# A change to a kernel

A Trainium2 kernel in raw Bass. Each change is traced through the code before it is run; then its result is given, and at the end why.

## The inputs

From the reference program:

~~~python
D_MODEL = 1024
BATCH = 1
SEQ = 256
DEPTH = 1
CHUNK = 64
N_MEM = 256
HEAD_DIM = 64
D_MIX = D_MODEL
FOX_HEADS = D_MIX // 2 // HEAD_DIM
CHK_HEADS = D_MIX // 2 // HEAD_DIM
D_FOX = FOX_HEADS * HEAD_DIM
D_CHK = CHK_HEADS * HEAD_DIM
LEFT_CHUNKS = 8
BAND = (LEFT_CHUNKS + 1) * CHUNK
MAX_REL = 128
N_REL = 2 * MAX_REL + 1
Q_BLOCK = 128
MEM_HEADS = 4
MEM_HEAD_DIM = D_MODEL // MEM_HEADS
D_FF = 4 * D_MODEL
EPS = 1e-6
D_IN = 3 * D_FOX + FOX_HEADS + 3 * D_CHK
GDN_HEAD_K = 128
GDN_HEAD_V = 128
GDN_HEADS = D_MODEL // GDN_HEAD_V
GDN_CONV = 4
GDN_CHUNK = 64
GDN_QK_DIM = GDN_HEADS * GDN_HEAD_K
GDN_V_DIM = GDN_HEADS * GDN_HEAD_V
GDN_CONV_DIM = 2 * GDN_QK_DIM + GDN_V_DIM
ATT_HEAD_DIM = 128
ATT_HEADS = D_MODEL // ATT_HEAD_DIM
ATT_KV_HEADS = 2
ATT_Q_DIM = ATT_HEADS * ATT_HEAD_DIM
ATT_KV_DIM = ATT_KV_HEADS * ATT_HEAD_DIM
IDX_HEADS = 8
IDX_DIM = 64
TOPK_MAX = 256
ROPE_THETA = 500000.0
ROPE_FRACTION = 4
D_FF_2 = 4 * D_MODEL
_drawn_inputs = setup_inputs
def setup_inputs(seed=0):
    out = dict(first_inputs(seed))
    for name, value in second_inputs(seed + 1).items():
        if name != "x":
            out[name + "_2"] = value
    return out
def setup_inputs(seed=0):
    import zlib
    import numpy as np
    out = dict(_drawn_inputs(seed))
    spreads = {}
    factors = {'norm_mix_g_2': 6.238,
     'gdn_norm_g_2': 8.0,
     'q_norm_g_2': 23.12,
     'k_norm_g_2': 22.991,
     'norm_mlp_g_2': 15.334}
    for name, (base, spread) in spreads.items():
        noise = np.random.default_rng([zlib.crc32(name.encode()), seed]).standard_normal(out[name].shape)
        drawn = base * np.exp(spread * noise) if base else spread * noise
        out[name] = __import__('jax').numpy.asarray(drawn.astype(out[name].dtype))
    for name, factor in factors.items():
        out[name] = (out[name] * factor).astype(out[name].dtype)
    return out
~~~

## The kernel

This version passes the check below. Parts that the changes do not touch are left out, as marked.

~~~python
from contextlib import ExitStack
import numpy as np
import concourse.bass as bass
from concourse import mybir
F32 = mybir.dt.float32
F32R = mybir.dt.float32r
ALU = mybir.AluOpType
ACT = mybir.ActivationFunctionType
AX_X = mybir.AxisListType.X
P = 128
S = 256
NT = S // P
# ... lines 13 to 34 left out
BLOCK, FIRST = 32, 5
# ... lines 36 to 81 left out
def weight_units(w):
    units, of = [], {}
# ... lines 84 to 97 left out
        of[tag] = of.get(tag, []) + ids
# ... lines 99 to 120 left out
    group("ga", "A", "w_in_2", O_GA, D)
    group("gb", "A", "w_in_2", O_GB, D)
    group("out2", "A", "w_out_2", 0, D)
# ... lines 124 to 126 left out
    bank, uses = 0, [0] * 4
# ... lines 128 to 142 left out
    def wait(self, eng, sem, k=1):
# ... lines 144 to 146 left out
def build_program(nc, w, consts, small, rel, out):
    units, of = weight_units(w)
    NU = len(units)
    ctx = ExitStack()
    with ctx:
# ... lines 152 to 266 left out
        blk_a = sb("blk_a", [P, BLOCK, BLOCK], at=e2)
        e2.close()
        blk_u = junk[:].rearrange("p (k j) -> p k j", j=BLOCK)
# ... lines 270 to 317 left out
        back_mm, back_copied, dt_mm, dt_add, dt_done, kdec_done, ap_mm, ap_done = [sem(n) for n in (
            "back_mm", "back_copied", "dt_mm", "dt_add", "dt_done", "kdec_done", "ap_mm", "ap_done")]
        blk_zero, blk_out, blk_in, blk_done, blk_back, a_done, pa_done, pa_mm = [sem(n) for n in (
            "blk_zero", "blk_out", "blk_in", "blk_done", "blk_back", "a_done", "p_part_done", "p_part_mm")]
        um_in = [sem("um_in0"), sem("um_in1")]
# ... lines 323 to 359 left out
        def unit_mm(pe, u, hi, lo, fresh=None, parts=range(4)):
# ... lines 361 to 367 left out
            if q["before"] is not None and parts[0] == 0:
# ... lines 369 to 372 left out
            if q["form"] == "A":
                for kk in parts:
# ... lines 375 to 384 left out
            else:
                for part in parts:
# ... lines 387 to 396 left out
            if parts[-1] == 3:
# ... lines 398 to 430 left out
        def tile_mm(pe, u, t, hi, lo, fresh=None, parts=range(4)):
# ... lines 432 to 434 left out
            for kk in parts:
# ... lines 436 to 740 left out
        PAIRS = [of[tag][j] for tag, j in (("out", -2), ("mq", 0), ("mo", -2), ("ff1", 0), ("ff2", -2), ("akv", 0), ("out2", -2),
# ... lines 742 to 901 left out
        def hidden_act(act, tag):
            for j in range(16 + 2):
                if j in (4, 6):
# ... lines 905 to 907 left out
                    else:
                        for g in range(2):
                            wait_added(act, "out2", g, t)
# ... lines 911 to 1014 left out
        def both(ap, n=NT):
# ... lines 1016 to 1061 left out
        def rope(dve, v, t, parts):
            n = parts[0][2][0].shape[-1]
            heads = parts[-1][1]
            tmp = [rope_t[:, j, 0:heads * n].rearrange("p (h d) -> p h d", h=heads) for j in range(4)]
            for j, o in enumerate((0, n, n, 0)):
                for a, b, tables in parts:
# ... lines 1068 to 1254 left out
        def gate_act(act, tag, j):
            u = of[tag][j]
            act.wait_ge(unit_done, u + 1)
            base = {"z": 0, "ga": 4, "gb": 8}[tag] + (j // 2) * 2
            for t in range(NT):
                n = base + t
                if tag == "gb" or j > 1 and tag == "ga":
                    wait_read(act, u - 2)
                cs = slice((j // 2) * 512, (j // 2 + 1) * 512)
                act.activation(zg[:, t, cs] if tag == "z" else tanh_g[:, n % 2, :], acc[units[u]["banks"][t]][:], ACT.Tanh, scale=0.5).then_inc(gate_tanh, 1)
        def gate_dve(dve, tag, j):
# ... lines 1266 to 1268 left out
            base = {"z": 0, "ga": 4, "gb": 8}[tag] + 2 * g
            for t in range(NT):
# ... lines 1271 to 1275 left out
                elif tag == "ga":
# ... lines 1277 to 1361 left out
            for hh in range(4):
                ts = slice(n * P, (n + 1) * P)
                i = pe.matmul(aux[b][:, hh * P:(hh + 1) * P], sel_l[0:40, 4 * g + hh, ts], sel_r[0:40, ts], start=True, stop=True)
            i.then_inc(dt_mm, 1)
        def dt_dve(dve, b):
            n, g = b // 2, b % 2
            dve.wait_ge(dt_mm, b + 1)
            dve.tensor_tensor(DT[:, n, 4 * g:4 * g + 4, :], aux[b][:].rearrange("p (h s) -> p h s", h=4),
                              both(cst[:, C_DMASK:C_DMASK + P], 4), ALU.add).then_inc(dt_add, 1)
        def dt_act(act, b):
            n, g = b // 2, b % 2
            act.wait_ge(dt_add, b + 1)
            v = DT[:, n, 4 * g:4 * g + 4, :]
            act.activation(v, v, ACT.Exp).then_inc(dt_done, 1)
        def kdec_dve(dve):
            dve.wait_ge(dt_done, 2)
            dve.tensor_tensor(kdec[:], khat[:, 0], DT[:, 0, :, P - 1:P].broadcast_to([P, GH, GD]), ALU.mult).then_inc(kdec_done, 1)
            dve.wait_ge(kdec_done, 1)
        def ap_pe(pe, k, b):
            n, g = b // 2, b % 2
            pe.wait_ge(back_copied, 8 + 4 * k)
            for hh in range(4):
                h = 4 * g + hh
                i = pe.matmul(aux[b][:, hh * P:(hh + 1) * P], khT[:, n, h, :], kbqT[:, n, k, h, :], start=True, stop=True)
            i.then_inc((ap_mm, pa_mm)[k], 1)
        def ap_dve(dve, k, b):
            n, g = b // 2, b % 2
            dve.wait_ge((ap_mm, pa_mm)[k], b + 1)
            dve.wait_ge(dt_done, b + 1)
            hs = slice(4 * g, 4 * g + 4)
            dve.tensor_tensor(APT[:, k, n, hs, :], four(aux[b]), DT[:, n, hs, :], ALU.mult).then_inc((a_done, pa_done)[k], 1)
        def level(l):
            return both(cst[:, C_LEVEL + l * P:C_LEVEL + (l + 1) * P], 4)
        FREE = (0, 1) if units[of["gb"][2]]["banks"][0] else (2, 3)
        T_BANK = (aux[2], acc[FREE[0]])
        U_BANK = (aux[3], acc[FREE[1]])
        R_BANK = tuple(acc[(b + 2) % 4] for b in FREE)
        NLEV = LEVELS - FIRST
        def bt_event(n, l, g):
            return 2 * (NLEV * n + l - FIRST) + g + 1
        t_event = bt_event
        def y_event(n, l, g):
            return 2 * ((NLEV + 1) * n + l - FIRST + 1) + g + 1
        def u_event(n, l, g):
            return 2 * (NLEV * n + l - FIRST - 1) + g + 1
        PITCH = BLOCK * (P + 1)
        blk_dram = [nc.dram_tensor(name, (NT, GH, P // BLOCK, PITCH), F32, kind="Internal").ap() for name in ("blk_a_dram", "blk_u_dram")]
        def rows_dram(d, n):
            return d[n].rearrange("h b q -> h (b q)")[:, 0:P * P].rearrange("h (r c) -> r h c", c=P)
        def diagonal_dram(d):
            return d.rearrange("n h b q -> (n h b) q")[:, 0:BLOCK * P].rearrange("p (i c) -> p i c", c=P)[:, :, 0:BLOCK]
        def blocks_zero_sp(sp):
            sp.wait_ge(cst_in, 16)
            flat = blk_dram[1].rearrange("n h b q -> (n h b q)").rearrange("(p k f) -> p k f", p=P, k=16)
            sp.dma_start(flat, cst[:, C_ZERO:C_ZERO + P + 1].unsqueeze(1).broadcast_to([P, 16, P + 1])).then_inc(blk_zero, 16)
        def blocks_in_sp(sp):
            for n in range(NT):
                sp.wait_ge(a_done, 2 * (n + 1))
                sp.dma_start(rows_dram(blk_dram[0], n), APT[:, 0, n]).then_inc(blk_out, 16)
            sp.wait_ge(blk_out, 16 * NT)
            sp.wait_ge(back_mm, 12)
            for half in range(2):
                sp.dma_start(blk_a[half * HALF:(half + 1) * HALF], diagonal_dram(blk_dram[0])).then_inc(blk_in, 16)
        def blocks_out_sp(sp):
            sp.wait_ge(blk_zero, 16)
            sp.wait_ge(blk_done, 1)
            for half in range(2):
# ... lines 1429 to 1455 stand in the diff
                        pool.wait_ge(y_mm, y_event(n, l - 1, g))
# ... lines 1457 to 1462 stand in the diff
                i.then_inc(y_mm, 1)
        def inv_tr_pe(pe, n, l, g):
            pe.wait_ge(t_done, t_event(n, l - 1, g))
            for hh in range(4):
                i = pe.transpose(U_BANK[g][:, hh * P:(hh + 1) * P], Tm[:, g, hh, :], ident())
            i.then_inc(ut_mm, 1)
        def inv_pe(pe, n, between):
            for l in range(FIRST, LEVELS):
                for g in range(2):
                    pe.wait_ge(bt_done, bt_event(n, l, g))
                    if l == FIRST:
                        pe.wait_ge(y_copied, y_event(n, l - 1, g))
                    else:
                        pe.wait_ge(t_done, t_event(n, l - 1, g))
                    for hh in range(4):
                        i = pe.matmul(aux[g][:, hh * P:(hh + 1) * P], Bt[:, g, hh, :], Tm[:, g, hh, :], start=True, stop=True)
                    i.then_inc(y_mm, 1)
                    if l > FIRST:
                        inv_tr_pe(pe, n, l, g)
                between(2 * (l - FIRST))
                for g in range(2):
                    pe.wait_ge(y_copied, y_event(n, l, g))
                    if l > FIRST:
                        pe.wait_ge(u_copied, u_event(n, l, g))
                    if n == 0 and l == FIRST and g:
                        for b, count in released(of["gb"][1]):
                            pe.wait_ge(acc_free[b], count)
                    for hh in range(4):
                        i = pe.matmul(T_BANK[g][:, hh * P:(hh + 1) * P], Um[n][:, g, hh, :], Yb[:, g, hh, :], start=True, stop=True)
                    i.then_inc(ty_mm, 1)
                between(2 * (l - FIRST) + 1)
        def inv_act_u(act, n, l, g):
            act.wait_ge(ut_mm, u_event(n, l, g))
            act.activation(Um[n][:, g], four(U_BANK[g]), ACT.Copy).then_inc(u_copied, 1)
        def inv_act(act, n, after):
            for l in range(FIRST - 1, LEVELS):
                for g in range(2):
                    act.wait_ge(y_mm, y_event(n, l, g))
                    dst = Tm if l < FIRST else Yb
                    act.activation(dst[:, g], four(aux[g]), ACT.Copy).then_inc(y_copied, 1)
                    if l > FIRST:
                        inv_act_u(act, n, l, g)
                after(l)
        def inv_dve(dve, n, after):
            for l in range(FIRST, LEVELS):
                for g in range(2):
                    dve.wait_ge(ty_mm, t_event(n, l, g))
                    dve.tensor_tensor(Tm[:, g], Tm[:, g], four(T_BANK[g]), ALU.subtract).then_inc(t_done, 1)
                after(l)
        def heads(pe, bank, g, f):
            for hh in range(4):
                a, b = f(4 * g + hh, hh)
                i = pe.matmul(bank[:, hh * P:(hh + 1) * P], a, b, start=True, stop=True)
            return i
        def res_pe(pe, k):
            for g in range(2):
                if k == 0:
                    pe.wait_ge(u_copied, u_event(0, LEVELS, g))
                    heads(pe, R_BANK[g], g, lambda h, hh: (Um[0][:, g, hh, :], vb[:, 0, h, :])).then_inc(r_mm, 1)
                if k == 1:
                    pe.wait_ge(r_copied, g + 1)
                    heads(pe, R_BANK[g], g, lambda h, hh: (APT[:, 1, 0, h, :], vnew[:, h, :])).then_inc(r_mm, 1)
                if k == 2:
                    pe.wait_ge(kdec_done, 1)
                    pe.wait_ge(r_copied, 2 + g + 1)
                    heads(pe, R_BANK[g], g, lambda h, hh: (kdec[:, h, :], vnew[:, h, :])).then_inc(r_mm, 1)
                if k == 3:
# ... lines 1530 to 1574 left out
                act.wait_ge(r_copied, 2 + g + 1)
            else:
                act.wait_ge(o_done, g + 1)
            if 8 * n + 4 * g:
                act.wait_ge(o_ss, 8 * n + 4 * g)
            for hh in range(4):
                c = 52 + 8 * n + 4 * g + hh
                act.activation(junk[:, hh * P:(hh + 1) * P], vb[:, n, 4 * g + hh, :], ACT.Square,
                               accum_out=hsum[:, c:c + 1]).then_inc(o_ss, 1)
        def merge_pool(pool, n, g):
            c = 52 + 8 * n + 4 * g
            pool.wait_ge(o_ss, 8 * n + 4 * (g + 1))
            pool.tensor_scalar(hsum[:, c:c + 4], hsum[:, c:c + 4], 1.0 / GD, EPS, ALU.mult, ALU.add)
            pool.drain()
            pool.tensor_tensor(hrms[:, c:c + 4], hsum[:, c:c + 4], half[:, 0:4], ALU.pow).then_inc(o_rms, 1)
        def merge_dve(dve, n, g):
            dve.wait_ge(o_rms, 2 * n + g + 1)
            dve.drain()
            for hh in range(4):
                h = 4 * g + hh
                o, c = vb[:, n, h, :], 52 + 8 * n + h
                dve.scalar_tensor_tensor(o, o, hrms[:, c:c + 1], zg[:, n, h * GD:(h + 1) * GD], ALU.mult, ALU.mult)
            dve.drain()
            cs = slice(g * 512, (g + 1) * 512)
            dve.scalar_tensor_tensor(xn[:, n, cs], xn[:, n, cs], 0.5, vb[:, n, 4 * g:4 * g + 4, :].rearrange("p h d -> p (h d)"),
                                     ALU.mult, ALU.add).then_inc(merged_done, 1)
        def plain_add(dve, tag, g, tiles=range(NT)):
            for t in tiles:
                wait_piece(dve, tag, g, t)
                b, cs = units[half_unit(tag, g)]["banks"][t], slice(g * 512, (g + 1) * 512)
                if tag == "down":
                    dve.wait_ge(r2_done, NT + t + 1)
                    dve.scalar_tensor_tensor(x[:, t, cs], acc[b][:], r2_col("mlp2", t), x[:, t, cs], ALU.mult, ALU.add).then_inc(acc_free[b], 1)
                else:
                    dve.tensor_tensor(x[:, t, cs], x[:, t, cs], acc[b][:], ALU.add).then_inc(acc_free[b], 1)
        def wait_added(eng, tag, g, t):
            b, n = released(of[tag][(g + 1) * len(of[tag]) // 2 - 1])[t]
            eng.wait_ge(acc_free[b], n)
        GATES = [("z", j) for j in range(4)] + [("ga", j) for j in range(4)] + [("gb", j) for j in range(4)]
        def gate_pair(q):
            return GATES[q - 1] if q >= 6 and q % 2 == 0 else None
        TOPK_UNITS = [("qkv", 0), ("qkv", 1), ("z", 0), ("z", 1), ("qkv", 2), ("qkv", 3), ("z", 2), ("z", 3)]
        def dsa_parts(i):
            return [(4 + q // 4, q % 4) for q in range(3 * i, 3 * i + 3) if q < 6 * 4]
        block = ctx.enter_context(nc.Block())
        @block.sync
        def _(sp):
            xr = w["x"][0].rearrange("(t p) d -> p t d", p=P)
            for t in range(NT):
                sp.dma_start(x[:, t, :], xr[:, t, :]).then_inc(x_in, 16)
            sp.dma_start(cst[:, 0:P], consts[:, 0:P]).then_inc(id_in, 16)
            sp.dma_start(sm[:, 0:V_NARROW], small[:, 0:V_NARROW]).then_inc(gain_in, 16)
            gpos = {of["fk"][0]: ("g_mix_post", 0), of["mo"][0]: ("g_mem_post", 4), of["ff2"][0]: ("g_ff_post", 8)}
            for u in range(NU):
                if u == 2:
                    sp.dma_start(sm[:, V_NARROW:], small[:, V_NARROW:]).then_inc(small_in, 16)
                    sp.dma_start(cst[:, P:], consts[:, P:]).then_inc(cst_in, 16)
                if u == 3:
                    sp.dma_start(mem[:], w["mem"][0].rearrange("(t p) d -> p t d", p=P)).then_inc(mem_in, 16)
                if u == 5:
                    sp.dma_start(relb[:], rel).then_inc(rel_in, 16)
                if u in gpos:
                    name, n = gpos[u]
                    if n:
                        sp.wait_ge(x_done, n)
                    sp.dma_start(gpost[:], w[name].broadcast_to([P, D])).then_inc(gpost_in, 16)
                if u == of["ff2"][0]:
# ... lines 1642 to 1647 stand in the diff
                dst = w_raw[u % RAW_SLOTS][:].rearrange("p (c n) -> p c n", c=units[u]["src"].shape[1])
                sp.dma_start(dst, units[u]["src"]).then_inc(w_loaded[u % RAW_SLOTS], 16)
            for g in range(2):
                for t in range(NT):
                    wait_added(sp, "down", g, t)
                    cs = slice(g * 512, (g + 1) * 512)
                    sp.dma_start(out[t * P:(t + 1) * P, cs], x[:, t, cs]).then_inc(stored, 16)
            sp.wait_ge(stored, 16 * 2 * NT)
        @block.gpsimd
        def _(pool):
            pool.wait_ge(set_done, 1)
            for n in ("mix", "mem"):
                for t in range(NT):
                    rstd_pool(pool, n, t)
            pool.wait_ge(gate_ct, 1)
            pool.wait_ge(cst_in, 16)
            pool.tensor_tensor(sel_l[0:8], sel_r[0:8, :].unsqueeze(1).broadcast_to([8, 8, S]),
                               cst[0:8, C_SEL:C_SEL + 8].unsqueeze(2).broadcast_to([8, 8, S]), ALU.mult).then_inc(sel_done, 1)
            rstd_y_pool(pool, 0, (0, 1))
            rstd_y_pool(pool, 1, (0,))
            rstd_y_pool(pool, 1, (1,))
            for post, pre in (("p_out", "mpre"), ("p_mo", "ff"), ("p_ff2", "mix2")):
                for t in range(NT):
                    rstd_pool(pool, post, t)
                    if pre == "mix2":
                        rstd_pool(pool, pre, t)
                if pre != "mix2":
                    for t in range(NT):
                        {"mpre": rstd_pool, "ff": r2_pool}[pre](pool, pre, t)
            gates2_pool(pool)
            conv_pool(pool, 0)
            conv_pool(pool, 1)
            aqk_pool(pool)
            for j in range(2, 10):
                conv_pool(pool, j)
            tok_rms_pool(pool, 0)
            conv_pool(pool, 10)
            conv_pool(pool, 11)
            tok_rms_pool(pool, 1)
            for n in range(NT):
                inv_pool(pool, n)
            for g in range(2):
                merge_pool(pool, 0, g)
            merge_pool(pool, 1, 0)
            merge_pool(pool, 1, 1)
            for t in range(NT):
                r2_pool(pool, "mlp2", t)
        @block.scalar
        def _(act):
            def x_piece(g, t):
                if g == 0:
                    act.wait_ge(x_in, 16 * NT)
            nt_act_stats(act, "mix", x, x_piece)
            for q in range(4):
                unit_hi(act, 0, q)
            act.wait_ge(gain_in, 16)
            nt_act(act, "mix", h_hi)
            for u in range(1, AHEAD):
                unit_hi(act, u)
            act_group(act, "fq")
            act.wait_ge(small_in, 16)
            act.activation(ws_hi[:], ws_raw, ACT.Copy).then_inc(ws_hi_done, 1)
            act_group(act, "fk")
            narrow_act(act, 8)
            act_unit(act, "fv", 0)
            act_unit(act, "fv", 1)
            advance_hi(act, of["cq"][0])
# ... lines 1715 to 1770 left out
            turn_act(act, "ff2", "p_ff2", "mix2", h_hi)
            act_unit(act, "akv", 0)
            act_unit(act, "akv", 1)
            narrow_act(act, 88)
            act_unit(act, "iq", 0)
            act_unit(act, "iq", 1)
            ik_act(act)
            act_unit(act, "aq", 0)
            gates2_act(act)
            idx_tr_act(act)
            act_unit(act, "aq", 1)
            gates2_act_eg(act)
            def between(j):
                if j % 2:
                    advance_hi(act, of["aq"][2 + j // 8], j // 2 % 4)
            idx_scores(act, "act", between)
            evacuate(act, "aq", 3)
            for k, (tag, j) in enumerate(TOPK_UNITS):
                advance_hi(act, of[tag][j])
                if k < 2:
                    aqk_act_squares(act, k)
                if k in (2, 3, 6, 7):
                    qkv_act_tanh(act, k - 2 if k < 4 else k - 4)
                if k == 4:
                    aqk_act_scale(act)
                if tag == "qkv":
                    qkv_act_in(act, j)
                elif j % 2:
                    gate_act(act, tag, j)
                if k == 5:
                    aqk_act(act)
            def between(i):
                for j, q in dsa_parts(i):
                    advance_hi(act, of["qkv"][j], q)
                    if j > 4 and q == 0:
                        qkv_act_in(act, j - 1)
                    if j > 5 and q == 2:
                        qkv_act_tanh(act, j - 2)
            attention_act(act, DSA, I_DSA, between)
            qkv_act_in(act, 9)
            qkv_act_tanh(act, 8)
            def gate_tick(q):
                advance_hi(act, of[GATES[q][0]][GATES[q][1]])
                if gate_pair(q):
                    gate_act(act, *gate_pair(q))
            for b in range(3):
                tok_act(act, b)
            advance_hi(act, of["qkv"][10])
            qkv_act_tanh(act, 9)
            for b in range(3, 6):
                tok_act(act, b)
            advance_hi(act, of["qkv"][11])
            qkv_act_in(act, 10)
            for b in range(6, 8):
                tok_act(act, b)
            gate_tick(4)
            qkv_act_in(act, 11)
            qkv_act_tanh(act, 10)
            gate_tick(5)
            qkv_act_tanh(act, 11)
            gate_tick(6)
            for b in range(4):
                dt_act(act, b)
            act.wait_ge(qkv_done, 12)
            for b in range(8, 12):
                tok_act(act, b)
            for b in range(12):
# ... lines 1838 to 1847 stand in the diff
                if l < FIRST:
                    res_act(act, 0)
                if l == FIRST:
                    res_act(act, 1)
                    res_act(act, 2)
                if l == FIRST + 1:
                    for g in range(2):
                        merge_act(act, 0, g)
                if l == LEVELS - 1:
                    advance_hi(act, of["out2"][0])
            inv_act(act, 1, after)
            quad_act(act, aux[0], 0, 0)
            for g in range(2):
                inv_act_u(act, 1, LEVELS, g)
            quad_act(act, aux[1], 0, 1)
            vnew_act(act)
            for g in range(2):
                merge_act(act, 1, g)
            for g in range(2):
                quad_act(act, aux[g], 1, g)
            for q in range(4):
                advance_hi(act, of["out2"][1], q)
            advance_hi(act, of["out2"][2])
            for q in (0, 1):
                advance_hi(act, of["out2"][-1], q)
            for g in range(2):
                gain_act(act, "mlp2", 0, g)
            for q in (2, 3):
                advance_hi(act, of["out2"][-1], q)
            for g in range(2):
                gain_act(act, "mlp2", 1, g)
            hidden_act(act, "up")
            for u in of["down"]:
                advance_hi(act, u)
        @block.vector
        def _(dve):
            dve.memset(minus1[:], -1.0)
            dve.memset(half[:], -0.5).then_inc(set_done, 1)
            dve.memset(sel_a[:], 1.0)
            dve.memset(sel_r[:], 1.0)
            dve.wait_ge(id_in, 16)
            nt_dve_scale(dve, "mix", x, xn)
            for j in range(2):
                for q in (2 * j, 2 * j + 1):
                    unit_lo(dve, 0, q)
                nt_dve(dve, "mix", h_hi, h_lo, (2 * j, 2 * j + 1))
            for u in range(1, AHEAD):
                unit_lo(dve, u)
            for u in of["fq"]:
                advance_lo(dve, u)
            dve.wait_ge(ws_hi_done, 1)
            dve.tensor_tensor(ws_lo[:], ws_raw, ws_hi[:].bitcast(F32), ALU.subtract).then_inc(ws_lo_done, 1)
            for tag in ("fk", "fv"):
                for u in of[tag]:
                    advance_lo(dve, u)
            N.wait(dve, narrow_done)
            v8 = [gate8[:, j, :].rearrange("p (t h) -> p t h", t=NT) for j in range(5)]
            dve.tensor_tensor(v8[0], aux[1][:, 0:16].rearrange("p (t h) -> p t h", t=NT),
                              bc8[:, 0, :].unsqueeze(1).broadcast_to([P, NT, 8]), ALU.add)
            dve.drain()
            dve.scalar_tensor_tensor(v8[1], v8[0], -1.0, v8[0], ALU.mult, ALU.min).then_inc(gate_v, 1)
            advance_lo(dve, of["cq"][0])
            dve.wait_ge(gate_a, 2)
            dve.scalar_tensor_tensor(v8[4], v8[0], 0.0, v8[3], ALU.min, ALU.subtract).then_inc(gate_v, 1)
            dve.wait_ge(rel_in, 16)
            dve.memset(relb[0:CHUNK, :, 3 * CHUNK:4 * CHUNK], NEG).then_inc(rel_done, 1)
            advance_lo(dve, of["cq"][1])
# ... lines 1915 to 1961 left out
            advance_lo(dve, of["akv"][1])
            advance_lo(dve, of["iq"][0])
            gates2_dve_in(dve)
            advance_lo(dve, of["iq"][1])
            idx_rope_dve(dve)
            advance_lo(dve, of["aq"][0])
            gates2_dve(dve)
            advance_lo(dve, of["aq"][1])
            gates2_dve_sum(dve)
            def between(j):
                if j % 2 == 0 and j or j == NT * IH - 1:
                    q = (j - 1) // 2
                    advance_lo(dve, of["aq"][2 + q // 4], q % 4)
            idx_scores(dve, "dve", between)
            def tick(k):
                tag, j = TOPK_UNITS[k]
                advance_lo(dve, of[tag][j])
                if k in (1, 2, 5, 6):
                    conv_dve(dve, TOPK_UNITS[k - 1][1])
                if k in (3, 4, 7):
                    qkv_dve(dve, TOPK_UNITS[k - 3][1])
                if k == 4:
                    gate_dve(dve, "z", 1)
                if k == 3:
                    aqk_dve(dve)
            topk_dve(dve, tick)
            def between(i):
                if i == 0:
                    gate_dve(dve, "z", 3)
                    qkv_dve(dve, 3)
                for j, q in dsa_parts(i - 1) if i else []:
                    advance_lo(dve, of["qkv"][j], q)
                    if j > 4 and q == 1:
                        conv_dve(dve, j - 1)
                    if j > 5 and q == 3:
                        qkv_dve(dve, j - 2)
            attention_dve(dve, DSA, I_DSA, between)
            conv_dve(dve, 9)
            qkv_dve(dve, 8)
            def gate_tick(q):
                advance_lo(dve, of[GATES[q][0]][GATES[q][1]])
                if gate_pair(q):
                    gate_dve(dve, *gate_pair(q))
            for b in range(3):
                tok_dve(dve, b)
            advance_lo(dve, of["qkv"][10])
            qkv_dve(dve, 9)
            for b in range(3, 6):
                tok_dve(dve, b)
            advance_lo(dve, of["qkv"][11])
            conv_dve(dve, 10)
            for b in range(6, 8):
                tok_dve(dve, b)
            gate_tick(4)
            conv_dve(dve, 11)
            qkv_dve(dve, 10)
            gate_tick(5)
            qkv_dve(dve, 11)
            for k in range(4):
                tok_scale_dve(dve, k)
            for b in range(4):
                dt_dve(dve, b)
            gate_tick(6)
            for k in range(4, 8):
                tok_scale_dve(dve, k)
            kdec_dve(dve)
            gate_tick(7)
# ... lines 2029 to 2039 stand in the diff
            def after(l):
                if l == FIRST:
                    rhs_dve(dve)
                if l == FIRST + 1:
                    qs_dve(dve)
                    merge_dve(dve, 0, 0)
                if l == LEVELS - 1:
                    merge_dve(dve, 0, 1)
                    advance_lo(dve, of["out2"][0])
            inv_dve(dve, 1, after)
            for g in range(2):
                quad_dve(dve, aux[g], 0, g)
            o_dve(dve)
            for g in range(2):
                merge_dve(dve, 1, g)
            for g in range(2):
                quad_dve(dve, aux[g], 1, g)
            for q in range(4):
                advance_lo(dve, of["out2"][1], q)
            plain_add(dve, "out2", 0)
            advance_lo(dve, of["out2"][2])
            plain_add(dve, "out2", 1, [0])
            for q in (0, 1):
                advance_lo(dve, of["out2"][-1], q)
            for g in range(2):
                gain_dve(dve, "mlp2", 0, g)
            plain_add(dve, "out2", 1, [1])
            for q in (2, 3):
                advance_lo(dve, of["out2"][-1], q)
            for g in range(2):
                gain_dve(dve, "mlp2", 1, g)
            hidden_dve(dve, "up")
            for u in of["down"][:-1]:
                advance_lo(dve, u)
            plain_add(dve, "down", 0)
            advance_lo(dve, of["down"][-1])
            plain_add(dve, "down", 1)
        @block.tensor
        def _(pe):
            normed = [0]
            def nt(n, src):
                nt_pe(pe, n, src)
                normed[0] += KC
            def mm(tag, *js, hi=h_hi, lo=h_lo, fresh=False, parts=range(4)):
                for j in js or range(len(of[tag])):
                    first = fresh and j < (2 if units[of[tag][j]]["form"] == "A" else 1)
                    unit_mm(pe, of[tag][j], hi, lo, normed[0] - KC if first else None, parts)
            def hidden_mm(tag):
                for j in range(len(of[tag]) - 2):
                    if j < len(of[tag]) // 2:
                        pe.wait_ge(hid_lo_done, HB["ff1" if tag == "ff2" else "up"] + 2 * j + 2)
                    mm(tag, j, hi=hid_hi, lo=hid_lo)
                pair_mm(pe, of[tag][-2], hid_hi, hid_lo)
            def head_mm(tag):
                pair_mm(pe, of[tag][0], h_hi, h_lo, normed[0], lambda t: nt_tile_pe(pe, xn, t))
                normed[0] += NT * KC
            def x_tile(tag, t):
                for g in range(2):
                    if tag in TURN:
                        pe.wait_ge(x_done, 2 * NT * TURN[tag] + 2 * t + g + 1)
                    else:
                        wait_added(pe, tag, g, t)
                    quad_pe(pe, tile_bank(t, g), x, t, g)
            def hidden_head(tag):
                pair_mm(pe, of[tag][0], h_hi, h_lo, normed[0],
                        within=lambda t: x_tile({"ff1": "mo", "up": "out2"}[tag], 1) if t == 0 else None)
                normed[0] += NT * KC
                mm(tag, 2)
                hid_tr_pe(pe, tag)
                mm(tag, *range(3, len(of[tag])))
# ... lines 2110 to 2112 left out
            mm("fq", fresh=True)
            mm("fk")
            pe.wait_ge(ws_lo_done, 1)
            narrow_mm(pe, 0, 8)
            mm("fv", 0)
            narrow_tr(pe, 8)
            mm("fv", 1)
            mm("cq")
            mm("ck", 0)
# ... lines 2122 to 2125 left out
            mm("ck", 1)
# ... lines 2127 to 2129 left out
            mm("cv", 0)
            pe.wait_ge(nt_lo, normed[0])
            pe.wait_ge(sel_done, 1)
            fb_pe(pe, lambda j: mm("cv", 1, parts=[j]))
            def between(p):
                if p == 2:
                    wait_copied(pe, "cv")
                for tag, j, q in fox_parts(p):
                    mm(tag, j, hi=m_hi, lo=m_lo, parts=[q])
# ... lines 2139 to 2154 left out
            pair_mm(pe, of["out"][-2], h_hi, h_lo, within=lambda t: x_tile("out", 0) if t else None)
            pair_mm(pe, of["mq"][0], h_hi, h_lo, normed[0], within=lambda t: x_tile("out", 1) if t == 0 else None)
            normed[0] += NT * KC
            mm("mq", 2)
            mq_pe_tr(pe)
            mm("mq", 3)
            pe.wait_ge(mq_copied, NT)
            u0, u1 = of["mo"][:2]
            fresh = normed[0]
            normed[0] += NT * KC
            def between(p):
                if p == 0:
                    wait_copied(pe, "mq")
                if p == len(MEM) // 2 - 1:
                    pe.wait_ge(y_done, I_MEM + 2)
                    pe.wait_ge(l_done, I_MEM + len(MEM))
                    quad_pe(pe, Y_BANK[0][0], y, 0, 0)
                if p == len(MEM) // 2:
                    pe.wait_ge(y_done, I_MEM + 4)
                    quad_pe(pe, Y_BANK[0][1], y, 0, 1)
                    banks_free(pe, u0)
                    tile_mm(pe, u0, 0, h_hi, h_lo, fresh)
            attention_pe(pe, MEM, I_MEM, between)
            pe.wait_ge(y_done, I_MEM + 6)
            quad_pe(pe, Y_BANK[1][0], y, 1, 0)
            tile_mm(pe, u1, 0, h_hi, h_lo, fresh)
            pe.wait_ge(y_done, I_MEM + 8)
            quad_pe(pe, Y_BANK[1][1], y, 1, 1)
            tile_mm(pe, u0, 1, h_hi, h_lo, fresh).then_inc(unit_done, 1)
            tile_mm(pe, u1, 1, h_hi, h_lo, fresh).then_inc(unit_done, 1)
            pair_mm(pe, of["mo"][-2], h_hi, h_lo, within=lambda t: x_tile("mo", 0) if t else None)
            hidden_head("ff1")
            hidden_mm("ff2")
            head_mm("akv")
            narrow_mm(pe, 8, 88)
            mm("iq", 0)
            narrow_tr(pe, 88)
            mm("iq", 1)
            mm("aq", 0)
            gates2_pe(pe)
            idx_tr_pe(pe)
            mm("aq", 1)
            gates2_pe_tm(pe)
            def between(j):
                if j % 2:
                    mm("aq", 2 + j // 8, parts=[j // 2 % 4])
            idx_scores(pe, "pe", between)
            for k, (tag, j) in enumerate(TOPK_UNITS):
                mm(tag, j)
                if k == 5:
                    aqk_pe(pe)
            pe.wait_ge(aT_copied, 5)
            wait_copied(pe, "akv")
            def between(i):
                for j, q in dsa_parts(i):
                    mm("qkv", j, parts=[q])
            attention_pe(pe, DSA, I_DSA, between)
            pe.wait_ge(y_done, I_DSA + len(DSA))
            for b in range(8):
                tok_pe(pe, b)
                if b in (2, 5):
                    mm("qkv", 10 + b // 3)
            mm("ga", 0, 1)
            for b in range(4):
                dt_pe(pe, b)
                mm("ga", 2, parts=[b])
            for b in range(8, 12):
# ... lines 2222 to 2240 stand in the diff
                inv_tr_pe(pe, 0, LEVELS, g)
            inv_first_pe(pe, 1)
            wait_copied(pe, "gb")
            res_pe(pe, 0)
            inv_pe(pe, 1, lambda slot: res_pe(pe, slot + 1) if slot < 4 else None)
            pe.wait_ge(merged_done, 1)
            quad_pe(pe, aux[0], xn, 0, 0)
            for g in range(2):
                inv_tr_pe(pe, 1, LEVELS, g)
            pe.wait_ge(merged_done, 2)
            quad_pe(pe, aux[1], xn, 0, 1)
            u0, u1, u2, u3 = of["out2"]
            fresh = normed[0]
            normed[0] += NT * KC
            res_pe(pe, 5)
            banks_free(pe, u0)
            tile_mm(pe, u0, 0, h_hi, h_lo, fresh, (0, 1))
            res_pe(pe, 6)
            tile_mm(pe, u0, 0, h_hi, h_lo, fresh, (2, 3))
            tile_mm(pe, u1, 0, h_hi, h_lo, fresh)
            banks_free(pe, u2)
            tile_mm(pe, u2, 0, h_hi, h_lo, fresh, (0, 1, 2))
            pe.wait_ge(merged_done, NT + 1)
            quad_pe(pe, aux[0], xn, 1, 0)
            tile_mm(pe, u2, 0, h_hi, h_lo, fresh, (3,))
            tile_mm(pe, u0, 1, h_hi, h_lo, fresh, (0, 1))
            pe.wait_ge(merged_done, NT + 2)
            quad_pe(pe, aux[1], xn, 1, 1)
            tile_mm(pe, u0, 1, h_hi, h_lo, fresh, (2, 3)).then_inc(unit_done, 1)
            tile_mm(pe, u1, 1, h_hi, h_lo, fresh).then_inc(unit_done, 1)
            tile_mm(pe, u3, 0, h_hi, h_lo, fresh).then_inc(tile_done, 1)
            tile_mm(pe, u2, 1, h_hi, h_lo, fresh).then_inc(unit_done, 1)
            tile_mm(pe, u3, 1, h_hi, h_lo, fresh, (0, 1))
            x_tile("out2", 0)
            tile_mm(pe, u3, 1, h_hi, h_lo, fresh, (2, 3)).then_inc(unit_done, 1)
            hidden_head("up")
            hidden_mm("down")
_STREAMED = ["x", "mem", "w_in", "w_mk", "w_mv", "w_out", "w_mq", "w_mo", "w_ff1", "w_ff2", "g_mix_post", "g_mem_post",
             "g_ff_post", "w_in_2", "w_out_2", "w_mlp_up_2", "w_mlp_down_2"]
def kernel(**inputs):
    import concourse.bacc as _bacc
    from concourse.bass_utils import run_bass_kernel_spmd as _run
    a = {name: np.asarray(v) for name, v in inputs.items()}
    nc = _bacc.Bacc("TRN2", target_bir_lowering=False, num_devices=1)
    arrays = {f"in_{name}": np.ascontiguousarray(a[name]) for name in _STREAMED}
    arrays["in_constants"] = constants()
    arrays["in_small"] = small_inputs(a)
    arrays["in_rel_rows"] = rel_rows(a["rel_bias"])
    aps = {name: nc.dram_tensor(name, v.shape, mybir.dt.from_np(v.dtype), kind="ExternalInput").ap()
           for name, v in arrays.items()}
    out = nc.dram_tensor("out_dram", (S, D), F32, kind="ExternalOutput").ap()
    build_program(nc, {name: aps[f"in_{name}"] for name in _STREAMED}, aps["in_constants"], aps["in_small"],
                  aps["in_rel_rows"], out)
    r = _run(nc, [arrays], core_ids=[0])
    return r.results[0]["out_dram"].reshape(1, S, D)
~~~

## The check

Each version is built for the chip and then run in the instruction-level simulator with its race detector on. The run must end, and the outputs must be finite and agree with the reference within bounds. A version can fail by a data race, a semaphore race, a deadlock, NaN or inf, wrong values, a read of memory that it has not written, or a refusal by the build. The simulator fills memory that was never written with NaN and refuses most reads of bytes that still belong to an earlier tile.

## Change 1, to the kernel above

~~~diff
--- before.py
+++ after.py
@@ -1429,27 +1429,29 @@
                 sp.dma_start(diagonal_dram(blk_dram[1])[:, half::2, :], blk_u[half * HALF:(half + 1) * HALF]).then_inc(blk_back, 16)
             sp.wait_ge(blk_back, 32)
             for n in range(NT):
+                sp.wait_ge((pa_mm, pa_done)[n], 4)
                 sp.dma_start(Um[n][:].rearrange("p g h s -> p (g h) s"), rows_dram(blk_dram[1], n)).then_inc(um_in[n], 16)
         def blocks_unit_dve(dve):
             dve.memset(junk[:], 0.0)
             dve.drain()
             for half in range(2):
                 dve.memset(junk[half * HALF:(half + 1) * HALF, half:BLOCK * BLOCK // 2:BLOCK + 2], 1.0)
-        def blocks_dve(dve):
+        def blocks_dve(dve, steps):
             dve.wait_ge(blk_in, 32)
-            for i in range(BLOCK - 1):
+            for i in steps:
                 m, n, r = i + 1, BLOCK - 1 - i, i // 2 + 1
                 t = blk_t[:, 0:r * n].rearrange("p (c j) -> p c j", j=n)
                 dve.drain()
                 dve.tensor_tensor(t, blk_u[:, 0:r, i:i + 1].broadcast_to([P, r, n]), blk_a[:, i:i + 1, m:].broadcast_to([P, r, n]), ALU.mult)
                 dve.drain()
                 e = dve.tensor_tensor(blk_u[:, 0:r, m:], blk_u[:, 0:r, m:], t, ALU.subtract)
-            e.then_inc(blk_done, 1)
+            if i == BLOCK - 2:
+                e.then_inc(blk_done, 1)
         def inv_pool(pool, n):
             for l in range(FIRST, LEVELS):
                 for g in range(2):
                     if l == FIRST:
-                        pool.wait_ge(pa_done, 4)
+                        pool.wait_ge(pa_mm, 4)
                         if n:
                             pool.wait_ge(y_mm, y_event(0, LEVELS - 1, g))
                     else:
@@ -1457,6 +1459,8 @@
                     pool.tensor_tensor(Bt[:, g], APT[:, 0, n, 4 * g:4 * g + 4, :], level(l), ALU.mult).then_inc(bt_done, 1)
         def inv_first_pe(pe, n):
             for g in range(2):
+                if n == 0:
+                    pe.wait_ge(pa_done, g + 1)
                 pe.wait_ge(um_in[n], 16)
                 for hh in range(4):
                     i = pe.transpose(aux[g][:, hh * P:(hh + 1) * P], Um[n][:, g, hh, :], ident())
@@ -1642,6 +1646,7 @@
                     blocks_zero_sp(sp)
                 if u == of["out2"][0]:
                     blocks_in_sp(sp)
+                if u == of["out2"][1]:
                     blocks_out_sp(sp)
                 if u >= RAW_SLOTS:
                     sp.wait_ge(unit_done, u - RAW_SLOTS + 1)
@@ -1838,10 +1843,11 @@
                 back_act(act, b)
                 if b == 3:
                     gate_tick(7)
-            for q in range(8, 12):
+                if b == 7:
+                    gate_tick(8)
+            for q in range(9, 12):
                 gate_tick(q)
-            gate_act(act, *GATES[11])
-            inv_act(act, 0, lambda l: None)
+            inv_act(act, 0, lambda l: gate_act(act, *GATES[11]) if l < FIRST else None)
             for g in range(2):
                 inv_act_u(act, 0, LEVELS, g)
             def after(l):
@@ -2029,11 +2035,13 @@
             blocks_unit_dve(dve)
             for b in range(4):
                 ap_dve(dve, 0, b)
+            gate_tick(8)
+            blocks_dve(dve, range(0, 14))
+            gate_tick(9)
+            blocks_dve(dve, range(14, BLOCK - 1))
             for b in range(4):
                 ap_dve(dve, 1, b)
-            gate_tick(8)
-            blocks_dve(dve)
-            for q in range(9, 12):
+            for q in range(10, 12):
                 gate_tick(q)
             gate_dve(dve, *GATES[11])
             inv_dve(dve, 0, lambda l: gate_norm_dve(dve, l - FIRST) if l < FIRST + NT else None)
@@ -2222,19 +2230,17 @@
                 tok_pe(pe, b)
             for b in range(4):
                 back_pe(pe, b)
-            mm("ga", 3, parts=[0])
+            mm("ga", 3)
             for b in range(4, 8):
                 back_pe(pe, b)
-            mm("ga", 3, parts=[1])
             for b in range(4):
                 ap_pe(pe, 0, b)
-            mm("ga", 3, parts=[2])
-            mm("ga", 3, parts=[3])
             for b in range(8, 12):
                 back_pe(pe, b)
+            mm("gb", 0)
             for b in range(4):
                 ap_pe(pe, 1, b)
-            mm("gb")
+            mm("gb", 1, 2, 3)
             inv_first_pe(pe, 0)
             inv_pe(pe, 0, lambda slot: None)
             for g in range(2):
~~~

### Trace

1. The diff, hunk by hunk.
- `blocks_out_sp`: adds `sp.wait_ge((pa_mm, pa_done)[n], 4)` before each `Um[n]` load.
- `blocks_dve(dve, steps)`: splits the substitution; `blk_done` is raised only if `i == BLOCK - 2`.
- `inv_pool`: at l == FIRST it waits on `pa_mm`, no longer `pa_done`.
- `inv_first_pe`: for n == 0 it waits `pa_done >= g + 1` before `aux[g]`.
- SP: `blocks_out_sp` moves from before the out2[0] load to before the out2[1] load.
- ACT: `gate_tick(8)` runs after `back_act` 7; `gate_act` of gb3 moves into `inv_act(0)`.
- DVE: order becomes k=0 products, tick 8, steps 0..13, tick 9, steps 14..30, k=1 products, ticks 10 and 11.
- PE: ga3 whole, after back 0..3; gb0 before `ap_pe(1)`; gb1..3 after it.

2. `Um` loads. Formerly `blk_done` followed `ap_dve(1, *)` on DVE, so it covered them. Now `blk_done` comes first, and the new waits replace it: `Um[0]` after all four k=1 matmul groups, `Um[1]` after all four products. Each semaphore reaches exactly 4 (b = 0..3). The placement of `Um` is left out, so which old operands it covers is not visible.

3. The split loop. The first call has i = 0..13: at i=0, m=1, n=31, r=1; at i=13, m=14, n=18, r=7. No increment, since 13 != 30. The second call starts at i=14, r=8, n=17, with `dve.drain()` before its first read of `blk_u`. At i=30, m=31, n=1, r=16 and `blk_done` rises once. The diagonal loop is unbroken. `blk_in` stays at 32, so waiting on it twice is harmless. Tick 9 between the calls has `gate_pair(9)` = None, because 9 is odd, so it does only `advance_lo`.

4. Does Pool still see a finished `APT[:, 0]`? Pool reads it after `pa_mm >= 4`. PE reaches `ap_pe(1)` only after `back_pe` 8..11 and `back_copied >= 12`. Those back groups follow `ap_pe(0)`, which filled all four aux banks, and reusing the banks needs `a_done`. The body of `back_pe` is left out. The relative order of back 8..11 and `ap_pe(0)` is unchanged, so any wait there still carries over. `Bt` is Pool's output; its bytes could overlay `khT` or `kbqT`, which `pa_mm` covers, while an overlay on `DT` would not be covered. The allocation is not printed.

5. PSUM: `ap_dve(1, b)` reads `aux[b]`. Who writes those banks next? `inv_first_pe` writes aux[0] after `pa_done >= 1` and aux[1] after `pa_done >= 2`. Those two are ordered directly.

6. aux[2] is harder. `T_BANK[0]` is `aux[2]`, written at l == FIRST, g=0, after `y_copied >= y_event(0, FIRST, 0)` = 2*1+0+1 = 3. Neither um_in[0] nor bt_done now implies `pa_done >= 3`. Can PE overwrite aux[2] before DVE reads it? The third `y_copied` comes from ACT at l == FIRST. Before it, `after(FIRST - 1)` runs `gate_act(gb3)`, which for tag "gb" executes `wait_read(act, u - 2)`, the read of gb1. DVE makes that read in `gate_tick(10)`, since `gate_pair(10)` is GATES[9] = gb1. Tick 10 follows all four `ap_dve(1, b)`. The chain DVE, ACT, PE therefore orders aux[2], provided `wait_read` means what its use says; its body is left out.

7. aux[3] is `U_BANK[0]`, first written by `inv_tr_pe` for l > FIRST after `t_done`, a DVE increment later than the products. `T_BANK[1]` is an acc bank of gb0/gb1; PE waits `acc_free` for `released(of["gb"][1])`, reached at tick 10. `R_BANK` is behind `wait_copied(pe, "gb")`.

8. Deadlock around `gate_act(gb3)`. DVE's `gate_dve(gb3)` waits for its tanh before `inv_dve`. ACT reaches it after two `y_mm`, from `inv_first_pe`. Those need um_in[0] and `pa_done` 2, both fed by DVE work before tick 10. ACT also needs gb3 finished, which precedes `inv_first_pe` on PE. No edge runs back to `gate_dve(gb3)`.

9. ACT tick 8 sits before `back_act` 8. It needs ga3 done, and PE now issues all of ga3 before back 4. If `advance_hi(gb0)` needs gb0 done, PE must pass back 8..11. Those reuse aux banks after `a_done`, and `ap_pe(0)` needs `back_copied >= 8`, given by `back_act` 7 just before tick 8. The matching `gate_dve(ga3)` is in DVE tick 8, after the k=0 products. gb0's banks were released by the read of ga1 in tick 6. The path is acyclic.

10. SP versus tick 9. DVE stalls in `advance_lo(gb1)` if that needs a unit whose load is behind `blocks_out_sp`, which needs `blk_done` from after tick 9. With a lookahead of three, gb1 asks for out2[0], loaded ahead of `blocks_out_sp`; the move in the diff makes that work. A lookahead of four would ask for out2[1] and hang. `AHEAD` and the body of `advance_lo` are left out. For lookahead three, tick 10 asks for out2[1]; SP then needs `blk_done` and `pa_done` 4, both earlier on DVE. ACT tick 10 may block too, but all `back_act` calls are behind it, so `ap_pe(1)` proceeds.

11. SP in the other direction: `blocks_in_sp` follows the gb3 load, which waits for an earlier unit's `unit_done`. PE can run gb0, `ap_pe(1)` and gb1 without `pa_done`, because `ap_pe(1)` waits only `back_copied >= 12`. DVE waiting on `blk_in` blocks only units whose lo parts come from tick 9 or later; with any lookahead of two or three gb1 is already prepared.

12. Earlier scratch use: `blk_t` and `blk_u` are now written before `ap_pe(1)` reads `khT` and `kbqT`. `blk_u` is `junk`, already initialised by `blocks_unit_dve` before the k=0 products, so that one is not newly early. `blk_t` has unseen placement; an overlay on `kbqT` would race. `blk_a` is loaded after `back_mm >= 12` in both versions, at the same SP point, so its safety against `ap_pe(1)` did not rest on the products before either.

13. Operands are unchanged in shape, engine and memory, and no new buffer appears. The riskiest access is the T matmul into aux[2], closed by `wait_read(act, u - 2)` in `gate_act` ahead of the third `y_copied`. What remains includes an unseen overlay of `blk_t`, `Bt` or `Um[0]` (a race) and an unseen lookahead of four (a hang). No printed line shows a fault; the forecast is a pass.

Verdict before the run: it passes the check (chance of passing: 75 in 100).

### Result

The version passed the check. It also gave the right result on a Trainium2 chip.

## Why change 1 passed

A near version failed with a data race:

~~~text
PsumBankConflict: PSUM bank conflict (core 0): PE WRITE(aux0) and the earlier DVE READ(aux0) both use PSUM bank 4, partitions 0-31, and nothing orders them: the earlier instruction is DVE instruction #771 and engine PE is only synchronized with DVE instructions through #770.
Prior Instruction I-3750 : DVE TensorTensor wait:S[dt_done]>=1 out=[dt.float32@s_APT_set+2048:[[4096, 128], [1, 512]]] in=[dt.float32@aux0_set:[[512, 128], [1, 512]], dt.float32@s_DT_set:[[2048, 128], [1, 512]]] op=AluOpType.mult  update:S[p_part_done]++1
[cut]
~~~

From that version to this one:

~~~diff
--- before.py
+++ after.py
@@ -1460,4 +1460,6 @@
         def inv_first_pe(pe, n):
             for g in range(2):
+                if n == 0:
+                    pe.wait_ge(pa_done, g + 1)
                 pe.wait_ge(um_in[n], 16)
                 for hh in range(4):
~~~

`blocks_dve` now finishes before the k=1 products `ap_dve(1, b)`, and `Um[0]` loads after only `pa_mm` reaches 4. `um_in[0]` therefore no longer implies that DVE has read aux[0] and aux[1]. Before the change, `blk_done` stood behind all four products on DVE's queue, and that protected the same transposes. Now `pe.wait_ge(pa_done, g + 1)` does: product b = g reads `aux[g]` and is increment g + 1.

The near version lacks only that wait. Its message names a PE write of aux0 against a DVE read of aux0 that updates `p_part_done`, with `dt_done>=1` and an output in `APT` at offset 2048: the product k = 1, b = 0. PE knew DVE only through #770, likely the last block subtraction, which raises `blk_done`; the read is #771. The same gap for aux[1] is likely, but not named.

aux[2] is ordered by another path: its first T matmul needs `y_copied` 3, which follows `gate_act` of gb3 and its `wait_read(act, u - 2)`, a read DVE makes in tick 10. aux[3] waits for a later `t_done`.

The rule, from the skill's PSUM page and the message, is that two engines must be ordered on one bank and quadrant. The page reports a hardware error and wrong data for a collision; the near version on a chip is not run.

The trace in hindsight. The forecast was right. Step 5 decided it: `pa_done >= 1` before aux[0], the bank that the near version's message names, and `pa_done >= 2` before aux[1]. Step 6 recounts correctly: `y_event(0, FIRST, 0)` is 3 and tick 10 reads gb1. Step 13 ranked aux[2] as riskiest; the run showed aux[0]. Steps 2, 4, 6, 9, 10, 11 and 12 lean on left-out placements or on the bodies of `back_pe`, `wait_read` and the advance functions. The result settles the doubts about the lookahead hang and about `blk_t` or `Bt` overlays in this version: the run ended without a race.

To carry over. When work on one engine is moved behind the increment that used to imply it, follow that increment's chain to each PSUM bank the moved work reads, and check that every later writer of those banks is still ordered after it, by its own wait or through a chain of other waits.
